# A change to a kernel

A Trainium2 kernel in raw Bass. Each change is traced through the code before it is run; then its result is given, and at the end why.

## The inputs

From the reference program:

~~~python
D_MODEL = 1024
BATCH = 1
SEQ = 256
DEPTH = 2
N_EVEN = (DEPTH + 1) // 2
N_ODD = DEPTH // 2
BLOCK = 128
EPS = 1e-6
MLA_HEADS = 8
MLA_NOPE = 64
MLA_ROPE = 32
MLA_V = 64
MLA_Q_RANK = 256
MLA_KV_RANK = 128
ROPE_THETA = 10000.0
DIL_HEADS = 8
DIL_HD = 64
DIL_PATTERNS = ((128, 1), (512, 4), (2048, 16))
DIFF_HEADS = 4
DIFF_HD = 64
SB_HEADS = 8
SB_HD = 64
REL_BUCKETS = 32
REL_MAX_DIST = 2048
REL_MAPS = 8
D_FF = 2816
N_EXPERTS = 8
TOP_K = 2
D_FF_EXPERT = 3584
MLA_IN = MLA_Q_RANK + MLA_KV_RANK + MLA_ROPE
EVEN_IN = MLA_IN + 3 * DIL_HEADS * DIL_HD
EVEN_MIX = MLA_HEADS * MLA_V + DIL_HEADS * DIL_HD
DIFF_W = DIFF_HEADS * 2 * DIFF_HD
ODD_IN = 3 * DIFF_W + 3 * SB_HEADS * SB_HD
ODD_MIX = DIFF_W + SB_HEADS * SB_HD
kernel_name = 'hybrid_mla_dilated_diff_stickbreak_moe'
F32 = jnp.float32
~~~

The reference program's inputs, by name, type and shape:

~~~text
x: float32 [1, 256, 1024]
c: float32 [1, 1024]
rel_bias: float32 [32, 8]
ada_mix_w: float32 [2, 1024, 3072]
ada_mix_b: float32 [2, 3072]
mix_pre_g: float32 [2, 1024]
mix_post_g: float32 [2, 1024]
ada_ffn_w: float32 [2, 1024, 3072]
ada_ffn_b: float32 [2, 3072]
ffn_pre_g: float32 [2, 1024]
ffn_post_g: float32 [2, 1024]
e_w_in: float32 [1, 1024, 1952]
e_q_norm_g: float32 [1, 256]
e_w_uq: float32 [1, 256, 768]
e_kv_norm_g: float32 [1, 128]
e_w_ukv: float32 [1, 128, 1024]
e_w_out: float32 [1, 1024, 1024]
ffn_w_gate: float32 [1, 1024, 2816]
ffn_w_up: float32 [1, 1024, 2816]
ffn_w_down: float32 [1, 2816, 1024]
o_w_in: float32 [1, 1024, 3072]
diff_lq1: float32 [1, 64]
diff_lk1: float32 [1, 64]
diff_lq2: float32 [1, 64]
diff_lk2: float32 [1, 64]
diff_sub_g: float32 [1, 128]
o_w_out: float32 [1, 1024, 1024]
router_w: float32 [1, 1024, 8]
router_b: float32 [1, 8]
moe_w_gate: float32 [1, 8, 1024, 3584]
moe_w_up: float32 [1, 8, 1024, 3584]
moe_w_down: float32 [1, 8, 3584, 1024]
~~~

## The kernel

This version passes the check below. Parts that the changes do not touch are left out, as marked.

~~~python
import math
from contextlib import ExitStack
import numpy as np
import concourse.bass as bass
from concourse import mybir
F32 = mybir.dt.float32
F32R = mybir.dt.float32r
I32 = mybir.dt.int32
U32 = mybir.dt.uint32
ACT = mybir.ActivationFunctionType
ALU = mybir.AluOpType
AX = mybir.AxisListType
# ... lines 13 to 15 left out
KT = D // P
# ... lines 17 to 25 left out
D_FF, D_FFE, NE = 2816, 3584, 8
FB = 256
# ... lines 28 to 38 left out
DENSE0 = EVEN_OUT0 + 4
DENSE_NB = D_FF // FB
ODD_IN0 = DENSE0 + 3 * DENSE_NB
ODD_OUT0 = ODD_IN0 + 12
MOE0 = ODD_OUT0 + 4
MOE_NB = D_FFE // FB
PIECES = 3 * KT
ACT_PIECES = 15
CREDIT = 8
# ... lines 48 to 82 left out
def build(nc, A, out):
# ... lines 84 to 133 left out
    x_hi, x_lo = sb("x_hi", [P, KT, S], F32R, ff), sb("x_lo", [P, KT, S], F32R, ff)
# ... lines 135 to 156 left out
    mod_ps, mod_used, mod_ready, gate_ps, gate_sb = (sem(n) for n in ("mod_ps", "mod_used", "mod_ready", "gate_ps", "gate_sb"))
# ... lines 158 to 173 left out
    class FfnSems:
        def __init__(self, name):
            self.x_hi, self.x_lo = ([sem(f"{name}_{n}{c}") for c in range(2)] for n in ("x_hi", "x_lo"))
            self.w_hi, self.w_lo, self.half_used = (sem(f"{name}_{n}") for n in ("w_hi", "w_lo", "half_used"))
            self.gu, self.silu, self.prod, self.hT_ps, self.h_hi, self.h_lo, self.down = (
                [sem(f"{name}_{n}{c}") for c in range(2)]
                for n in ("gu", "silu", "prod", "hT_ps", "h_hi", "h_lo", "down"))
    dense_s, moe_s = FfnSems("dense"), FfnSems("moe")
    pick_ready, pick_g_ready, pick_gT_ps, pick_gT_sb = sem("pick_ready"), sem("pick_g_ready"), sem("pick_gT_ps"), sem("pick_gT_sb")
    gath_ps, ytok_dve, ytok_act = ([sem(f"{n}{c}") for c in range(2)] for n in ("gath_ps", "ytok_dve", "ytok_act"))
    x_tok_dve, x_tok_act, x_tok_dve1, x_tok_act1 = (sem(n) for n in ("x_tok_dve", "x_tok_act", "x_tok_dve1", "x_tok_act1"))
    x_tok_mul = [sem(f"x_tok_mul{c}") for c in range(2)]
    scat_ps, y_added = sem("scat_ps"), sem("y_added")
# ... lines 187 to 202 left out
    def with_second(eng, flag, work, skipped):
        if flag is None:
            work()
            return
        with eng.If(flag > 0):
            work()
        with eng.Else():
            for s in skipped:
                eng.sem_inc(s, 1)
# ... lines 212 to 267 left out
    def _(sp):
        sp.dma_start(c_col[:], A["c_cols"]).then_inc(c_in, 16)
        def slot_free(n):
# ... lines 271 to 273 left out
            for lo, hi, s, before in ((0, EVEN_IN0, ada_unit_used, 0), (EVEN_IN0, GATE0, even_unit_used, 0),
                                      (GATE0, EVEN_UP0, ada_unit_used, ADA_UNITS), (EVEN_UP0, DENSE0, even_unit_used, 6),
                                      (ODD_IN0, MOE0, odd_unit_used, 0)):
                if lo <= old < hi:
                    sp.wait_ge(s, before + old - lo + 1)
            if DENSE0 <= old < ODD_IN0:
                sp.wait_ge(dense_s.w_lo, CREDIT + old - DENSE0 + 1)
# ... lines 281 to 314 left out
        def ffn_loads(u0, nb, w_gate, w_up, w_down, lo_done, older, e=None):
            more = 0 if e is None else e * (3 * nb)
            gate = w_gate.rearrange("o (k p) f -> (o p) k f", p=P)
            up = w_up.rearrange("o (k p) f -> (o p) k f", p=P)
            down = w_down.rearrange("o (g k p) d -> (o p) g k d", p=P, k=2)
            def free(idx, it):
                sp.wait_ge(lo_done, more + it * 6 + (CREDIT + idx + 1 - RING))
            def gate_up(idx, b, half, it=0):
                r = ring[(u0 + idx) % RING][:].rearrange("p (k n) -> p k n", k=4)
                s = landed[(u0 + idx) % RING]
                c0 = b * FB
                k0 = 4 * half
                src_g, src_u = gate[:, k0:k0 + 4, bass.ds(c0, FB)], up[:, k0:k0 + 4, bass.ds(c0, FB)]
                free(idx, it)
                sp.dma_start(r[:, :, 0:FB], src_g).then_inc(s, 16)
                sp.dma_start(r[:, :, FB:2 * FB], src_u).then_inc(s, 16)
            def down_rows(idx, b, it=0):
                r = ring[(u0 + idx) % RING][:].rearrange("p (k n) -> p k n", k=2)
                s = landed[(u0 + idx) % RING]
                src = down[:, bass.ds(b, 1), :, :].rearrange("p o k d -> p (o k) d")
# ... lines 335 to 337 left out
            def step(s, idx, it=0):
                gate_up(idx, s + 1, 0, it)
                gate_up(idx + 1, s + 1, 1, it)
                down_rows(idx + 2, s, it)
            older(1)
            gate_up(0, 0, 0)
            older(2)
            gate_up(1, 0, 1)
            older(6)
            step(0, 2)
            turns = (nb - 2) // 2
            with sp.Fori(0, turns) as it:
                step(2 * it + 1, 5, it)
                step(2 * it + 2, 8, it)
            for s in range(1 + 2 * turns, nb - 1):
                step(s, 2 + 3 * s)
            down_rows(3 * nb - 1, nb - 1)
        ffn_loads(DENSE0, DENSE_NB, A["ffn_w_gate"], A["ffn_w_up"], A["ffn_w_down"], dense_s.w_lo,
                  lambda i: sp.wait_ge(even_unit_used, 6 + DENSE0 - EVEN_UP0 - 6 + i))
# ... lines 357 to 360 left out
        with sp.Fori(0, NE) as e:
            ex = [A[n][0][bass.ds(e, 1)] for n in ("moe_w_gate", "moe_w_up", "moe_w_down")]
            ffn_loads(MOE0, MOE_NB, *ex, moe_s.w_lo, lambda i: sp.wait_ge(odd_unit_used, MOE0 - ODD_IN0 - 6 + i), e)
# ... lines 364 to 408 left out
    def _(pe):
        mm = nc.tensor.matmul
        for f in (dense_s, moe_s):
            for s in (f.half_used, *f.gu, *f.hT_ps, *f.down):
# ... lines 413 to 548 left out
        pe.wait_ge(rope_ready, 1)
        def even_maps(i):
            if i < DIL_H:
                r = slice(64 * (i % 2), 64 * (i % 2) + HD)
                return [(qT2[r, i // 2, :], kT2[r, i // 2, :])]
            return [(qT[0:QK, i - DIL_H, :], kT[0:QK, i - DIL_H, :])]
        H0 = DIL_H + MLA_H
        for i in range(H0 + 3):
            if i < H0:
                softmax_head(i, even_maps(i), 1)
            if 2 <= i < H0 + 2:
                transpose_head(i - 2, 2)
            if i >= 3:
                h = i - 3
                v = v2 if h < DIL_H else v1
                values(h, 4, slice(64 * (h % 2), 64 * (h % 2) + HD), v[:, :, (h % 8) * HD:(h % 8 + 1) * HD])
        def out_projection(u0, used):
            for n in range(4):
                tokens(u0 + n, n, oT).then_inc(used, 1)
        pe.wait_ge(o_sb, H0)
        gate(0)
        out_projection(EVEN_OUT0, even_unit_used)
        shift_scale(1)
# ... lines 572 to 578 stand in the diff
                pe.wait_ge(f.w_hi, un + (CREDIT + 1))
                pe.wait_ge(f.w_lo, un + (CREDIT + 1))
            def gate_up(un, blk):
                def chunk(c):
                    pe.wait_ge(f.prod[c], blk + CREDIT)
                    for k in range(KT):
                        t = k // 4
                        if k % 4 == 0:
                            w_ready(un + t)
                        wh = w_hi[t][:, (k % 4) * 512:(k % 4 + 1) * 512]
                        wl = w_lo[t][:, (k % 4) * 512:(k % 4 + 1) * 512]
                        xh, xl = x_hi[:, k, c * P:(c + 1) * P], x_lo[:, k, c * P:(c + 1) * P]
                        mm(ps[:, c, :], xh, wh, start=(k == 0), stop=False)
                        mm(ps[:, c, :], xl, wh, start=False, stop=False)
                        last = mm(ps[:, c, :], xh, wl, start=False, stop=(k == KT - 1))
                        if c == 0 and k == 3:
                            last.then_inc(f.half_used, 1)
                    return last
                with_second(pe, flag, lambda: chunk(1).then_inc(f.gu[1], 1), [f.gu[1]])
                chunk(0).then_inc(f.gu[0], 1)
            def hidden_T(blk):
                def chunk(c):
                    pe.wait_ge(f.prod[c], blk + (CREDIT + 1))
                    pe.wait_ge(f.h_lo[c], blk + CREDIT)
                    for i in range(2):
                        last = nc.tensor.transpose(ps[:, 2 + c, i * P:(i + 1) * P], prod[:, c, i * P:(i + 1) * P], k_ident[:])
                    last.then_inc(f.hT_ps[c], 1)
                with_second(pe, flag, lambda: chunk(1), [f.hT_ps[1]])
                chunk(0)
            def down(un, blk, first=False, final=False):
                if first and y_free:
                    y_free()
                def chunk(c):
                    pe.wait_ge(f.h_hi[c], blk + (CREDIT + 1))
                    pe.wait_ge(f.h_lo[c], blk + (CREDIT + 1))
                    w_ready(un)
                    for i in range(2):
                        hh, hl = h_hi[:, c, i * P:(i + 1) * P], h_lo[:, c, i * P:(i + 1) * P]
                        for n in range(2):
                            o = ps[:, 4 + 2 * c + n, :]
                            wh = w_hi[2][:, i * D + n * 512:i * D + (n + 1) * 512]
                            wl = w_lo[2][:, i * D + n * 512:i * D + (n + 1) * 512]
                            mm(o, hh, wh, start=(first and i == 0), stop=False, skip_group_check=True)
                            mm(o, hl, wh, start=False, stop=False, skip_group_check=True)
                            last = mm(o, hh, wl, start=False, stop=(final and i == 1), skip_group_check=True)
                    return last
                with_second(pe, flag, lambda: chunk(1).then_inc(f.down[1], 1), [f.down[1]])
                chunk(0).then_inc(f.down[0], 1)
            def step(s, idx, it=0, first=False):
                gate_up(un0 + 6 * it + idx, blk0 + s + 1)
                down(un0 + 6 * it + idx + 2, blk0 + s, first)
                hidden_T(blk0 + s + 1)
            gate_up(un0, blk0)
            if between:
# ... lines 633 to 648 stand in the diff
        for i in range(12):
            bank = i % 8
            if i == 2:
                pe.wait_ge(gate_sb, 3)
            if i >= 8:
                pe.wait_ge(proj_dve, 6 + (i - 8) // 2 + 1)
                pe.wait_ge(proj_act, 6 + (i - 8) // 2 + 1)
            (tokens(ODD_IN0 + i, bank, hT) if i in (4, 5, 10, 11) else features(ODD_IN0 + i, bank)).then_inc(odd_unit_used, 1)
        pe.wait_ge(proj_dve, 12)
        pe.wait_ge(proj_act, 12)
        first_head[0] = H0
        for j in range(DIFF_H + 3):
            i = H0 + j
            if j < DIFF_H:
                softmax_head(i, [(qT[64 * m:64 * m + HD, j, :], kT[64 * m:64 * m + HD, j, :]) for m in range(2)], 2)
            if 2 <= j < DIFF_H + 2:
                transpose_head(i - 2, 4)
            if j >= 3:
                values(i - 3, 6, slice(0, P), v1[:, :, (j - 3) * P:(j - 2) * P])
        def sb_qk(h):
            r = slice(64 * (h % 2), 64 * (h % 2) + HD)
            return qT2[r, h // 2, :], kT2[r, h // 2, :]
        for p in range(PAIRS + 2):
# ... lines 672 to 728 left out
        pe.wait_ge(gate_sb, 4)
        def gather(s):
            for j in range(KT):
                for c in range(2):
                    last = mm(ps[:, j // 4, (j % 4) * P:(j % 4 + 1) * P], xn[:, c, j * P:(j + 1) * P],
                              pick[:, c, s * P:(s + 1) * P], start=(c == 0), stop=(c == 1))
            last.then_inc(gath_ps[s], 1)
        def gather_second(flag, n):
            def work():
                pe.wait_ge(x_tok_dve, n + 1)
                pe.wait_ge(x_tok_act, n + 1)
                gather(1)
            with_second(pe, flag, work, [gath_ps[1]])
# ... lines 742 to 747 left out
        def scatter(flag, n):
            pe.wait_ge(pick_gT_sb, n + 1)
            for s in (ytok_dve[0], ytok_act[0]):
                pe.wait_ge(s, n + (CREDIT + 1))
            def out(chunks):
                for c in range(2):
                    for half in range(2):
                        for s in chunks:
                            last = mm(ps[:, 4 + 2 * c + half, :], pick_gT[:, s, c * P:(c + 1) * P],
                                      y_tok[:, s, half * 512:(half + 1) * 512], start=(s == chunks[0]), stop=(s == chunks[-1]))
                last.then_inc(scat_ps, 1)
            with pe.If(flag > 0):
                for s in (ytok_dve[1], ytok_act[1]):
                    pe.wait_ge(s, n + (CREDIT + 1))
                out([0, 1])
            with pe.Else():
                out([0])
        def flag_at(i):
            return pe.value_load(two_chunks[0:1, i], min_val=0, max_val=1)
        pe.wait_ge(route_ready, 1)
        pe.wait_ge(pick_ready, 1)
        gather(0)
        gather_second(flag_at(slice(1, 2)), 0)
        with pe.Fori(0, NE) as e:
            last_flag, flag, next_flag = (flag_at(bass.ds(e + i, 1)) for i in range(3))
            pe.wait_ge(moe_s.h_lo[0], e * MOE_NB + CREDIT)
# ... lines 774 to 784 stand in the diff
        scatter(flag_at(slice(NE, NE + 1)), NE)
    @block.scalar
    def _(act):
        chain = Chain(act, act_chain)
        do = nc.scalar.activation
        for f in (dense_s, moe_s):
            for s in (f.w_hi, *f.silu, *f.h_hi, *f.x_hi):
                act.sem_inc(s, CREDIT)
        for s in ytok_act:
            act.sem_inc(s, CREDIT)
        for dst, src in EARLY_LOADS:
            act.dma_start(dst, src).then_inc(early_in, 16)
        def load_rows(m):
            act.dma_start(gate_row[:], A["ada_b"][m:m + 1, 2 * D:3 * D].partition_broadcast(P)).then_inc(rows_in, 16)
            act.dma_start(post_row[:], A["post_g"][m:m + 1, :].partition_broadcast(P)).then_inc(rows_in, 16)
        def sqrt_table():
            do(table[:], k_ones[:, 0:1], ACT.Sqrt)
        def prenorm(m):
            for c in range(2):
                if m > 0:
                    act.wait_ge(x_new, 2 * (m - 1) + c + 1)
                last = do(xn[:, c, :], x_sb[:, c, :], ACT.Square, accum_out=ssq[:, c:c + 1])
            last.then_inc(ssq_ready, 1)
# ... lines 808 to 872 left out
            if i < H0:
                exps(i, 1)
            if 2 <= i < H0 + 2:
                pT_copy(i - 2, 2)
            if i >= 3:
                h = i - 3
                act.wait_ge(o_ps, h + 1)
                rows = slice(64 * (h % 2), 64 * (h % 2) + HD)
                chunk = 4 + h // 2 if h < DIL_H else (h - DIL_H) // 2
                do(oT[rows, chunk, :], ps[rows, 4 + h % 2, 0:S], ACT.Copy).then_inc(o_sb, 1)
        def out_squares(used, n0, after=None):
            sqrt_table()
            for n in range(4):
                act.wait_ge(used, n0 + n + 1)
                for c in range(2):
                    last = do(xn[:, c, n * UCOL:(n + 1) * UCOL], ps[:, n, c * UCOL:(c + 1) * UCOL], ACT.Square,
                              accum_out=y_ssq[:, c, n:n + 1])
                last.then_inc(y_squared, 1)
                if after:
                    after(n)
            rsqrt_act(rs_v[:], rs_r[:])
        def next_input(m):
            act.wait_ge(y_gated, m)
# ... lines 896 to 902 stand in the diff
                Unit(u0 + idx).wait(act, uses + it)
                act.wait_ge((f.half_used, f.gu[0], f.down[0])[t], blk + CREDIT)
                do(w_hi[t][:], ring[(u0 + idx) % RING][:], ACT.Copy).then_inc(f.w_hi, 1)
            def silu(blk):
                def chunk(c):
                    act.wait_ge(f.gu[c], blk + (CREDIT + 1))
                    act.wait_ge(f.prod[c], blk + CREDIT)
                    do(g_silu[:, c, :], ps[:, c, 0:FB], ACT.Silu).then_inc(f.silu[c], 1)
                with_second(act, flag, lambda: chunk(1), [f.silu[1]])
                chunk(0)
            def hidden(blk):
                def chunk(c):
                    act.wait_ge(f.hT_ps[c], blk + (CREDIT + 1))
                    act.wait_ge(f.down[c], blk + CREDIT)
                    do(h_hi[:, c, :], ps[:, 2 + c, 0:FB], ACT.Copy).then_inc(f.h_hi[c], 1)
                with_second(act, flag, lambda: chunk(1), [f.h_hi[1]])
                chunk(0)
            def step(s, idx, it=0):
                hi(0, idx, blk0 + s + 1, it)
                silu(blk0 + s)
                hi(1, idx + 1, blk0 + s + 1, it)
                hidden(blk0 + s)
                hi(2, idx + 2, blk0 + s, it)
            if e is not None:
                hi(0, 0, blk0)
                hi(1, 1, blk0)
            if between:
                between()
            step(0, 2)
            turns = (nb - 2) // 2
            with act.Fori(0, turns) as it:
                step(2 * it + 1, 5, it)
# ... lines 935 to 943 stand in the diff
                do(w_hi[n][:], ring[(DENSE0 + n) % RING][:], ACT.Copy).then_inc(dense_s.w_hi, 1)
        out_squares(even_unit_used, 10, first_weights)
        next_input(1)
        act.wait_ge(hT_dve, 2)
        act.wait_ge(hT_act, 2)
        do(x_hi[:], hT[:], ACT.Copy).then_inc(dense_s.x_hi[0], 1)
        ffn(dense_s, DENSE0, DENSE_NB)
        sqrt_table()
        act.wait_ge(dense_s.down[0], CREDIT + DENSE_NB)
        act.wait_ge(dense_s.down[1], CREDIT + DENSE_NB)
        do(xn[:, 0, :], ps[:, 4:6, :], ACT.Square, accum_out=ssq[:, 0:1]).then_inc(y_squared, 1)
        act.wait_ge(y_half, 1)
        do(xn[:, 1, :], ps[:, 6:8, :], ACT.Square, accum_out=ssq[:, 1:2]).then_inc(ssq_ready, 1)
        rsqrt_act(rs_v[:], rs_r[:])
        bias_tiles(act, 1)
        next_input(2)
        for i in range(1, 12, 2):
            act.wait_ge(odd_unit_used, i + 1)
            bank = ps[:, i % 8, :]
            if i in (5, 11):
                do((v1 if i == 5 else v2)[:, :, S:2 * S], bank, ACT.Copy).then_inc(proj_act, 1)
            else:
                dst = {1: qT, 3: kT, 7: qT2, 9: kT2}[i]
# ... lines 967 to 983 left out
                t, b0 = sc[:, p % 2, :, :], 4 * (p % 2)
                act.wait_ge(z_ps, p + 1)
                if p >= 2:
                    act.wait_ge(a_ps, p - 1)
                chain.link(do(t, ps[:, b0:b0 + 2, 0:TRI], ACT.Abs))
                chain.link(do(t, t, ACT.Exp, scale=-1.0))
                do(t, t, ACT.Ln, bias=1.0).then_inc(z_ln, 1)
            if p == 0:
                for first in (True, False):
                    wide_rsqrt_act(lat_v[:, 0:4, :], lat_t[:, 0:4, :], lat_r[:, 0:4, :], first)
            if 1 <= p <= PAIRS:
                act.wait_ge(a_sb, p)
                w = pr[:, (p - 1) % 2, :, :]
                do(w, w, ACT.Exp).then_inc(w_sb, 1)
            if p >= 2:
                act.wait_ge(so_ps, p - 1)
                for i in range(2):
                    rows = slice(64 * i, 64 * i + HD)
                    last = do(oT[rows, 4 + p - 2, :], ps[rows, 6 + i, 0:S], ACT.Copy)
                last.then_inc(so_sb, 1)
        out_squares(odd_unit_used, 12)
        next_input(3)
# ... lines 1006 to 1012 stand in the diff
            for j in range(4, KT):
# ... lines 1014 to 1024 stand in the diff
            do(pick_gT[:], ps[:, 2, :], ACT.Copy).then_inc(pick_gT_sb, 1)
            def chunk(c):
                act.wait_ge(moe_s.down[c], n * MOE_NB + CREDIT)
                do(y_tok[:, c, 512:D], ps[:, 5 + 2 * c, :], ACT.Copy).then_inc(ytok_act[c], 1)
            with_second(act, flag, lambda: chunk(1), [ytok_act[1]])
            chunk(0)
        def flag_at(i):
# ... lines 1032 to 1042 stand in the diff
        act.wait_ge(y_added, NE + 2)
        for c in range(2):
            last = do(y_tok[:, c, :], y_sb[:, c, :], ACT.Square, accum_out=ssq[:, c:c + 1])
        last.then_inc(ssq_ready, 1)
        rsqrt_act(rs_v[:], rs_r[:])
    @block.vector
    def _(dve):
        chain = Chain(dve, dve_chain)
        v = nc.vector
        for f in (dense_s, moe_s):
            for s in (f.w_lo, *f.prod, *f.h_lo, *f.x_lo):
                dve.sem_inc(s, CREDIT)
        for s in ytok_dve:
            dve.sem_inc(s, CREDIT)
        def normalise(m, ready=False):
            if not ready:
                ssq_count[0] += 1
                dve.wait_ge(ssq_ready, ssq_count[0])
            mean_dve([(ssq[:], D, rs_v[:])])
            rsqrt_dve(dve, chain, rs_v[:], rs_t[:], rs_r[:])
        ssq_count = [0]
        def prenorm(m):
            normalise(m)
# ... lines 1066 to 1073 left out
        def gate(m):
# ... lines 1075 to 1077 left out
            v.tensor_tensor(gate_row[:], o, gate_row[:], ALU.add).then_inc(gate_sb, 1)
            dve.wait_ge(gate_sb, m + 1)
# ... lines 1080 to 1181 left out
        def gated_columns(used, n0, squared, after=None):
            for n in range(4):
                dve.wait_ge(used, n0 + n + 1)
                dve.wait_ge(y_squared, squared + n + 1)
                w = slice(n * UCOL, (n + 1) * UCOL)
                last = v.tensor_tensor(y_sb[:, :, w], ps[:, n, :].rearrange("p (c n) -> p c n", c=2),
                                       gate_row[:, w].unsqueeze(1).to_broadcast([P, 2, UCOL]), ALU.mult)
                if n == 3:
                    last.then_inc(y_gated, 1)
                if after:
                    after(n)
        def residual(m, gated, parts):
            if parts:
                chain.link(v.tensor_reduce(ssq[:], y_ssq[:], AX.X, ALU.add))
            normalise(m, ready=parts)
            dve.wait_ge(y_gated, m + 1)
            for c in range(2):
                v.scalar_tensor_tensor(out=x_sb[:, c, :], in0=gated[:, c, :], scalar=rs_r[:, c:c + 1], in1=x_sb[:, c, :],
                                       op0=ALU.mult, op1=ALU.add).then_inc(x_new, 1)
            dve.wait_ge(x_new, 2 * (m + 1))
        def next_input(m):
            residual(m - 1, y_sb, m != 2)
            prenorm(m)
# ... lines 1205 to 1211 stand in the diff
                dve.wait_ge(f.w_hi, un0 + 6 * it + (idx + CREDIT + 1))
                v.tensor_tensor(w_lo[t][:], ring[(u0 + idx) % RING][:], w_hi[t][:].bitcast(F32), ALU.subtract).then_inc(f.w_lo, 1)
            def product(blk):
                def chunk(c):
                    dve.wait_ge(f.silu[c], blk + (CREDIT + 1))
                    dve.wait_ge(f.hT_ps[c], blk + CREDIT)
                    v.tensor_tensor(prod[:, c, :], ps[:, c, FB:2 * FB], g_silu[:, c, :], ALU.mult).then_inc(f.prod[c], 1)
                with_second(dve, flag, lambda: chunk(1), [f.prod[1]])
                chunk(0)
            def hidden(blk):
                def chunk(c):
                    dve.wait_ge(f.h_hi[c], blk + (CREDIT + 1))
                    v.tensor_tensor(h_lo[:, c, :], ps[:, 2 + c, 0:FB], h_hi[:, c, :].bitcast(F32), ALU.subtract).then_inc(f.h_lo[c], 1)
                with_second(dve, flag, lambda: chunk(1), [f.h_lo[1]])
                chunk(0)
            def step(s, idx, it=0, added=None):
                lo(0, idx, it)
                product(blk0 + s)
                lo(1, idx + 1, it)
                if added:
                    added()
                hidden(blk0 + s)
                lo(2, idx + 2, it)
            if e is not None:
                lo(0, 0)
                lo(1, 1)
            if between:
                between()
            step(0, 2, added=added)
            turns = (nb - 2) // 2
            with dve.Fori(0, turns) as it:
                step(2 * it + 1, 5, it)
# ... lines 1244 to 1252 stand in the diff
                v.tensor_tensor(w_lo[n - 1][:], ring[(DENSE0 + n - 1) % RING][:], w_hi[n - 1][:].bitcast(F32),
                                ALU.subtract).then_inc(dense_s.w_lo, 1)
        gated_columns(even_unit_used, 10, 0, first_weights)
        next_input(1)
        dve.wait_ge(dense_s.x_hi[0], CREDIT + 1)
        v.tensor_tensor(x_lo[:], hT[:], x_hi[:].bitcast(F32), ALU.subtract).then_inc(dense_s.x_lo[0], 1)
        gate(1)
        ffn(dense_s, DENSE0, DENSE_NB)
        dve.wait_ge(dense_s.down[0], CREDIT + DENSE_NB)
        dve.wait_ge(dense_s.down[1], CREDIT + DENSE_NB)
        v.tensor_tensor(y_sb[:, 1, :], ps[:, 6:8, :].rearrange("p b n -> p (b n)"), gate_row[:], ALU.mult).then_inc(y_half, 1)
        dve.wait_ge(y_squared, 5)
        v.tensor_tensor(y_sb[:, 0, :], ps[:, 4:6, :].rearrange("p b n -> p (b n)"), gate_row[:], ALU.mult).then_inc(y_gated, 1)
        next_input(2)
        gate(2)
        for i in range(0, 12, 2):
            dve.wait_ge(odd_unit_used, i + 1)
            bank = ps[:, i % 8, :]
            if i in (4, 10):
                v.tensor_copy((v1 if i == 4 else v2)[:, :, 0:S], bank).then_inc(proj_dve, 1)
            elif i == 6:
                v.tensor_scalar(qT2[:, 0:2, :], bank, HD ** -0.5, None, ALU.mult).then_inc(proj_dve, 1)
            else:
# ... lines 1276 to 1326 left out
        v.memset(y_sb[:], 0.0).then_inc(y_added, 1)
        dve.wait_ge(y_added, 1)
# ... lines 1329 to 1346 left out
        chain.link(v.tensor_tensor(r_w1[:], r_e[:], r_w0[:], ALU.mult))
        for c in range(2):
            chain.mark(v.tensor_scalar(r_m0[:, c, :], r_m0[:, c, :], r_w0[:, c:c + 1], None, ALU.mult))
        chain.wait()
        for c in range(2):
            chain.mark(v.scalar_tensor_tensor(out=gate_of[:, c, 1:1 + NE], in0=r_m1[:, c, :], scalar=r_w1[:, c:c + 1], in1=r_m0[:, c, :],
                                              op0=ALU.mult, op1=ALU.add))
        chain.wait()
        dve.wait_ge(router_mask, 1)
        dve.wait_ge(pos_ps, 1)
        chain.mark(v.scalar_tensor_tensor(out=slot_of[:, :, 1:1 + NE], in0=ps[:, 1, 0:2 * NE].rearrange("p (c n) -> p c n", c=2),
                                          scalar=1.0, in1=r_mask[:], op0=ALU.add, op1=ALU.mult))
        chain.mark(v.tensor_scalar(two_chunks[0:1, 1:1 + NE], ps[0:1, 1, 2 * NE:3 * NE], P + 0.5, None, ALU.is_gt))
        chain.wait()
        v.tensor_scalar(slot_of[:], slot_of[:], -1.0, None, ALU.add).then_inc(route_ready, 1)
        dve.wait_ge(route_ready, 1)
        def picks(col):
            for c in range(2):
                last = v.tensor_scalar(pick[:, c, :], k_iota[:], slot_of[:, c, col], None, ALU.is_equal)
            last.then_inc(pick_ready, 1)
        def last_picks(n, col):
            dve.wait_ge(pick_gT_ps, n + CREDIT)
            for c in range(2):
# ... lines 1370 to 1376 stand in the diff
            t = x_tok[:, 0:4, :]
            v.tensor_tensor(t, ps[:, 0, :].rearrange("p (j n) -> p j n", j=4), mod_scale[:, 3, 0:4].unsqueeze(2).to_broadcast([P, 4, P]),
# ... lines 1379 to 1391 stand in the diff
                dve.wait_ge(scat_ps, n + CREDIT)
                v.tensor_copy(y_tok[:, c, 0:512], ps[:, 4 + 2 * c, :]).then_inc(ytok_dve[c], 1)
            with_second(dve, flag, lambda: chunk(1), [ytok_dve[1]])
            chunk(0)
        def add_scattered(n):
            dve.wait_ge(scat_ps, n + (CREDIT + 1))
            dve.wait_ge(y_added, n + 1)
            for c in range(2):
                last = v.tensor_tensor(y_sb[:, c, :], ps[:, 4 + 2 * c:6 + 2 * c, :].rearrange("p b n -> p (b n)"), y_sb[:, c, :], ALU.add)
            last.then_inc(y_added, 1)
        def flag_at(i):
# ... lines 1403 to 1415 stand in the diff
        add_scattered(NE)
        dve.wait_ge(y_added, NE + 2)
        for c in range(2):
            last = v.tensor_tensor(xn[:, c, :], y_sb[:, c, :], gate_row[:], ALU.mult)
        last.then_inc(y_gated, 1)
        residual(3, xn, False)
    ctx.close()
def kernel(**inputs):
    import concourse.bacc as bacc
    from concourse.bass_utils import run_bass_kernel_spmd
    nc = bacc.Bacc("TRN2", target_bir_lowering=False, num_devices=1)
    arrays = {name: np.ascontiguousarray(inputs[name]) for name in _INS}
    for name, mix, ffn in (("ada_w", "ada_mix_w", "ada_ffn_w"), ("ada_b", "ada_mix_b", "ada_ffn_b"),
                           ("pre_g", "mix_pre_g", "ffn_pre_g"), ("post_g", "mix_post_g", "ffn_post_g")):
        a, b = np.asarray(inputs[mix]), np.asarray(inputs[ffn])
        arrays[name] = np.stack([a[0], b[0], a[1], b[1]])
    def columns(a, lead=0):
        a = np.asarray(a)
        a = a.reshape(a.shape[:lead] + (a.shape[lead] // P, P) + a.shape[lead + 1:])
        return np.ascontiguousarray(np.moveaxis(a, lead + 1, 0))
    arrays["c_cols"] = columns(inputs["c"][0])
    arrays["ada_b_cols"] = columns(arrays["ada_b"][:, 0:2 * D], 1)
    arrays["pre_cols"] = columns(arrays["pre_g"], 1)
# ... lines 1439 to 1449 left out
~~~

## The check

Each version is built for the chip and then run in the instruction-level simulator with its race detector on. The run must end, and the outputs must be finite and agree with the reference within bounds. A version can fail by a data race, a semaphore race, a deadlock, NaN or inf, wrong values, a read of memory that it has not written, or a refusal by the build. The simulator fills memory that was never written with NaN and refuses most reads of bytes that still belong to an earlier tile. The race detector takes semaphore waits and drains, with what follows from them, as order. Queue order serves between TensorE's matmuls and transposes, except in the row-tile case below; on another engine it does not order a compute instruction's write after an earlier compute instruction's read, whatever the distance. It also counts as data races, when nothing orders them, two engines on one PSUM bank and 32-partition quadrant, reads included; two matmuls from different row tiles of one tiling mode into one bank and quadrant; and two Pool instructions in which different Q7 cores both read or both write the same 16 partitions, the cores being counted from each operand's start partition. A wait on an engine's compute instruction covers its earlier compute instructions. Most reads of SBUF or PSUM bytes last written under another tensor's name are refused, padding included.

## Change 1, to the kernel above

~~~diff
--- before.py
+++ after.py
@@ -572,7 +572,7 @@
         transposes(1)
         pe.wait_ge(gate_sb, 1)
         gate(1)
-        def ffn(f, u0, nb, flag=None, e=None, between=None, y_free=None):
+        def ffn(f, u0, nb, flag=None, e=None, between=None, y_free=None, fetch_next=None, fetched=None):
             blk0 = 0 if e is None else e * nb
             un0 = 0 if e is None else e * (3 * nb)
             def w_ready(un):
@@ -633,16 +633,26 @@
                 between()
             hidden_T(blk0)
             step(0, 2, first=True)
-            turns = (nb - 2) // 2
+            turns = (nb - 3) // 2
             with pe.Fori(0, turns) as it:
                 step(2 * it + 1, 5, it)
                 step(2 * it + 2, 8, it)
-            for s in range(1 + 2 * turns, nb - 1):
+            for s in range(1 + 2 * turns, nb - 2):
                 step(s, 2 + 3 * s)
-            return lambda: down(un0 + 3 * nb - 1, blk0 + nb - 1, final=True)
+            s = nb - 2
+            if fetch_next:
+                fetch_next()
+                down(un0 + 3 * s + 4, blk0 + s)
+                fetched()
+                gate_up(un0 + 3 * s + 2, blk0 + s + 1)
+            else:
+                gate_up(un0 + 3 * s + 2, blk0 + s + 1)
+                down(un0 + 3 * s + 4, blk0 + s)
+            hidden_T(blk0 + s + 1)
+            down(un0 + 3 * nb - 1, blk0 + nb - 1, final=True)
         pe.wait_ge(dense_s.x_hi[0], CREDIT + 1)
         pe.wait_ge(dense_s.x_lo[0], CREDIT + 1)
-        ffn(dense_s, DENSE0, DENSE_NB, y_free=lambda: pe.wait_ge(gate_sb, 2))()
+        ffn(dense_s, DENSE0, DENSE_NB, y_free=lambda: pe.wait_ge(gate_sb, 2))
         modulation(2)
         transposes(2)
         wait_hT(2)
@@ -774,11 +784,14 @@
             pick_gates_T(e)
             for s in (moe_s.x_hi[0], moe_s.x_lo[0], moe_s.x_hi[1], moe_s.x_lo[1]):
                 pe.wait_ge(s, e + (CREDIT + 1))
-            last_down = ffn(moe_s, MOE0, MOE_NB, flag, e, between=lambda: scatter(last_flag, e),
-                            y_free=lambda: pe.wait_ge(y_added, e + 2))
-            pe.wait_ge(pick_ready, e + 2)
-            gather(0)
-            last_down()
+            def fetch_next():
+                pe.wait_ge(pick_ready, e + 2)
+                gather(0)
+            def fetched():
+                pe.wait_ge(x_tok_dve, e + 2)
+                pe.wait_ge(x_tok_act, e + 2)
+            ffn(moe_s, MOE0, MOE_NB, flag, e, between=lambda: scatter(last_flag, e),
+                y_free=lambda: pe.wait_ge(y_added, e + 2), fetch_next=fetch_next, fetched=fetched)
             gather_second(next_flag, e + 1)
         pe.wait_ge(moe_s.h_lo[0], NE * MOE_NB + CREDIT)
         pick_gates_T(NE)
@@ -896,7 +909,7 @@
             load_rows(m)
             prenorm(m)
             modulated(m)
-        def ffn(f, u0, nb, flag=None, e=None, between=None):
+        def ffn(f, u0, nb, flag=None, e=None, between=None, fetch_next=None):
             blk0 = 0 if e is None else e * nb
             uses = 0 if e is None else e * (3 * nb // RING)
             def hi(t, idx, blk, it=0):
@@ -935,9 +948,11 @@
                 step(2 * it + 2, 8, it)
             for s in range(1 + 2 * turns, nb - 1):
                 step(s, 2 + 3 * s)
+            if fetch_next:
+                fetch_next()
+            hi(2, 3 * nb - 1, blk0 + nb - 1)
             silu(blk0 + nb - 1)
             hidden(blk0 + nb - 1)
-            hi(2, 3 * nb - 1, blk0 + nb - 1)
         def first_weights(n):
             if n < 2:
                 Unit(DENSE0 + n).wait(act)
@@ -1006,7 +1021,7 @@
         act.wait_ge(router_sub, 1)
         do(r_e[:], r_e[:], ACT.Exp).then_inc(router_exp, 1)
         def gathered(s, n):
-            own, other = ((x_tok_act, x_tok_dve), (x_tok_act1, x_tok_dve1))[s]
+            own = (x_tok_act, x_tok_act1)[s]
             act.wait_ge(gath_ps[s], n + (CREDIT + 1))
             act.wait_ge(moe_s.x_lo[0], n + (CREDIT + s))
             act.wait_ge(moe_s.x_lo[1], n + CREDIT)
@@ -1014,11 +1029,17 @@
                 last = do(x_tok[:, j, :], ps[:, 1, (j - 4) * P:(j - 3) * P], ACT.Identity,
                           scale=mod_scale[:, 3, j:j + 1], bias=mod_shift[:, 3, j:j + 1])
             last.then_inc(own, 1)
+        def split(s, n):
+            own, other = ((x_tok_act, x_tok_dve), (x_tok_act1, x_tok_dve1))[s]
+            act.wait_ge(moe_s.gu[0], n * MOE_NB + CREDIT)
             act.wait_ge(own, n + 1)
             act.wait_ge(other, n + 1)
             do(x_hi[:, :, s * P:(s + 1) * P], x_tok[:], ACT.Copy).then_inc(moe_s.x_hi[s], 1)
         def gathered_second(flag, n):
-            with_second(act, flag, lambda: gathered(1, n), [x_tok_act1, moe_s.x_hi[1]])
+            def work():
+                gathered(1, n)
+                split(1, n)
+            with_second(act, flag, work, [x_tok_act1, moe_s.x_hi[1]])
         def last_outputs(flag, n):
             act.wait_ge(pick_gT_ps, n + (CREDIT + 1))
             act.wait_ge(scat_ps, n + CREDIT)
@@ -1032,11 +1053,13 @@
             return act.value_load(two_chunks[0:1, i], min_val=0, max_val=1)
         act.wait_ge(route_ready, 1)
         gathered(0, 0)
+        split(0, 0)
         gathered_second(flag_at(slice(1, 2)), 0)
         with act.Fori(0, NE) as e:
             last_flag, flag, next_flag = (flag_at(bass.ds(e + i, 1)) for i in range(3))
-            ffn(moe_s, MOE0, MOE_NB, flag, e, between=lambda: last_outputs(last_flag, e))
-            gathered(0, e + 1)
+            ffn(moe_s, MOE0, MOE_NB, flag, e, between=lambda: last_outputs(last_flag, e),
+                fetch_next=lambda: gathered(0, e + 1))
+            split(0, e + 1)
             gathered_second(next_flag, e + 1)
         last_outputs(flag_at(slice(NE, NE + 1)), NE)
         sqrt_table()
@@ -1205,7 +1228,7 @@
             shift_scale(m)
             modulated(m)
         gate(0)
-        def ffn(f, u0, nb, flag=None, e=None, between=None, added=None):
+        def ffn(f, u0, nb, flag=None, e=None, between=None, added=None, fetch_next=None):
             blk0 = 0 if e is None else e * nb
             un0 = 0 if e is None else e * (3 * nb)
             def lo(t, idx, it=0):
@@ -1244,9 +1267,11 @@
                 step(2 * it + 2, 8, it)
             for s in range(1 + 2 * turns, nb - 1):
                 step(s, 2 + 3 * s)
+            if fetch_next:
+                fetch_next()
+            lo(2, 3 * nb - 1)
             product(blk0 + nb - 1)
             hidden(blk0 + nb - 1)
-            lo(2, 3 * nb - 1)
         def first_weights(n):
             if 1 <= n < 3:
                 dve.wait_ge(dense_s.w_hi, CREDIT + n)
@@ -1370,7 +1395,7 @@
                 last = v.tensor_scalar(pick_g[:, c, :], k_iota[:], slot_of[:, c, col], gate_of[:, c, col], ALU.is_equal, ALU.mult)
             last.then_inc(pick_g_ready, 1)
         def gathered(s, n):
-            own, other = ((x_tok_dve, x_tok_act), (x_tok_dve1, x_tok_act1))[s]
+            own = (x_tok_dve, x_tok_dve1)[s]
             dve.wait_ge(gath_ps[s], n + (CREDIT + 1))
             dve.wait_ge(moe_s.x_lo[0], n + (CREDIT + s))
             dve.wait_ge(moe_s.x_lo[1], n + CREDIT)
@@ -1379,13 +1404,18 @@
                             ALU.mult).then_inc(x_tok_mul[s], 1)
             dve.wait_ge(x_tok_mul[s], n + 1)
             v.tensor_tensor(t, t, mod_shift[:, 3, 0:4].unsqueeze(2).to_broadcast([P, 4, P]), ALU.add).then_inc(own, 1)
+        def split(s, n):
+            own, other = ((x_tok_dve, x_tok_act), (x_tok_dve1, x_tok_act1))[s]
             dve.wait_ge(own, n + 1)
             dve.wait_ge(other, n + 1)
             dve.wait_ge(moe_s.x_hi[s], n + (CREDIT + 1))
             v.tensor_tensor(x_lo[:, :, s * P:(s + 1) * P], x_tok[:], x_hi[:, :, s * P:(s + 1) * P].bitcast(F32),
                             ALU.subtract).then_inc(moe_s.x_lo[s], 1)
         def gathered_second(flag, n):
-            with_second(dve, flag, lambda: gathered(1, n), [x_tok_mul[1], x_tok_dve1, moe_s.x_lo[1]])
+            def work():
+                gathered(1, n)
+                split(1, n)
+            with_second(dve, flag, work, [x_tok_mul[1], x_tok_dve1, moe_s.x_lo[1]])
         def last_outputs(flag, n):
             def chunk(c):
                 dve.wait_ge(moe_s.down[c], n * MOE_NB + CREDIT)
@@ -1403,13 +1433,15 @@
             return dve.value_load(two_chunks[0:1, i], min_val=0, max_val=1)
         picks(slice(1, 2))
         gathered(0, 0)
+        split(0, 0)
         gathered_second(flag_at(slice(1, 2)), 0)
         with dve.Fori(0, NE) as e:
             last_flag, flag, next_flag = (flag_at(bass.ds(e + i, 1)) for i in range(3))
             last_picks(e, bass.ds(e, 1))
             picks(bass.ds(e + 2, 1))
-            ffn(moe_s, MOE0, MOE_NB, flag, e, between=lambda: last_outputs(last_flag, e), added=lambda: add_scattered(e))
-            gathered(0, e + 1)
+            ffn(moe_s, MOE0, MOE_NB, flag, e, between=lambda: last_outputs(last_flag, e), added=lambda: add_scattered(e),
+                fetch_next=lambda: gathered(0, e + 1))
+            split(0, e + 1)
             gathered_second(next_flag, e + 1)
         last_picks(NE, slice(NE, NE + 1))
         last_outputs(flag_at(slice(NE, NE + 1)), NE)
~~~

### Trace

**Step 1. The hunks in order.**
- PE `ffn` signature gains `fetch_next` and `fetched`.
- PE `ffn` tail: `turns` becomes `(nb - 3) // 2`, block nb-2 is peeled and the last `down` runs inline. It touches banks 0 to 7, `gu`, `down`, `hT_ps` and `x_tok_*`.
- The dense call loses its trailing `()`.
- The PE expert loop moves `gather(0)` (banks 0 and 1, `gath_ps[0]`) ahead of block nb-2's `down`, with new waits on `x_tok_dve` and `x_tok_act`.
- ACT `ffn`: signature; `fetch_next` after the steps; `hi(2, 3 * nb - 1, ...)` before the last `silu`.
- ACT `gathered` is divided: `gathered` fills `x_tok`, and `split` writes `x_hi` after a new wait on `moe_s.gu[0]`. Calls follow.
- DVE: the same three alterations, with `lo(2, 3 * nb - 1)` ahead of the last `product` and `split` writing `x_lo`.

**Step 2. Loop counts on PE.** Dense has nb = 2816/256 = 11, so turns = 4: the loop covers s = 1 to 8, `range(9, 9)` is empty, and s = 9 is peeled. MoE has nb = 14, so turns = 5: the loop covers s = 1 to 10, `range(11, 12)` gives s = 11, and s = 12 is peeled. The peeled block uses units 3s+2 = 38, 39 for `gate_up` and 3s+4 = 40 for `down`, as `step(s, 2 + 3 * s)` would. The final `down` takes 41. Every block appears once, and ACT and DVE still run s = 0 to 12 plus the tail.

**Step 3. Dense tail.** PE issues gate_up(10), down(9), hidden_T(10), down(10). ACT's moved `hi(2, 32, 10)` waits `down[0] >= 10 + CREDIT`, which down(9) supplies. Can down(9) depend on something ACT now issues later? It needs `h_hi` and `h_lo` of block 9, made by `hidden(9)` inside ACT and DVE step(9), and unit 31, also from that step. All precede the moved line. DVE's `lo(2, 32)` waits `w_hi`, so the overwrite of `w_lo[2]` follows down(9) through ACT's wait. `silu(10)` and `product(10)` follow without a cycle.

**Step 4. MoE tail, deadlock, expert e = 0.** PE: step(11) = gate_up(12), down(11), hidden_T(12). Then `pick_ready >= 2`, gather(0), down(12), `x_tok_dve >= 2` and `x_tok_act >= 2`, gate_up(13), hidden_T(13), down(13).

ACT: step(12) = hi 38 (`half_used` from gate_up(12)), silu(12), hi 39 (`gu[0]` of block 12), hidden(12) (hidden_T(12), down(11)), hi 40 (down(11)). None needs anything PE issues after the gather. Then `gathered(0, 1)` waits `gath_ps[0] >= 1 + 9 = 10`. With credit 8, the opening gather(0) makes 9 and this one 10; the credit itself sits in left-out lines.

DVE step(12) needs the same PE events plus ACT's `w_hi`, `silu` and `h_hi`. `picks(e + 2)` ran before its `ffn`, so `pick_ready` is 2. Both gathered halves raise `x_tok_*` to 2 and PE goes on. ACT's `hi(2, 41, 13)` needs down(12), which PE issues before `fetched`, and down(12) needs only block 12's hidden values and unit 40. No circle forms, and e = 7 repeats it with `x_tok_* >= 9`.

**Step 5. Do banks 0 and 1 stay exclusive?** Before gather(0), the last users are silu(12) and product(12). hidden_T(12) waits `f.prod[c]` at 12 + 9 (plus 14e) for each active chunk, and `product` waits on `silu`, so both readers are finished. If flag is 0, gate chunk 1 never wrote bank 1 in this expert; its previous readers, ACT's gathered(0, e) or, where the expert before had two chunks, that expert's silu(13) and product(13) of chunk 1, finished before PE passed `x_hi[0]` and `x_lo[0]`.

After the gather, DVE reads bank 0 and ACT bank 1. gate_up(13) writes them only after `fetched()`, whose two counters are incremented by the last instructions reading those banks; DVE's bank read is its first multiply, which `x_tok_mul` orders before the add. down(12) between them writes banks 4 to 7.

Then gather_second writes banks 0 and 1 again after hidden_T(13) has waited on prod of block 13. Its own `x_tok` waits are already met, but they are no longer what protects those banks; hidden_T(13) closes that gap.

**Step 6. PSUM bits.** The Trainium skill says a `first_mm` matmul clears bits over its own 2 KiB bank only. gather(0) starts in banks 0 and 1, and gate_up(13) opens with `start=(k == 0)` in each bank. The running sums in banks 4 to 7 are untouched, so moving the gather between down(11) and down(12) costs no partial sum.

**Step 7. Could `x_hi` and `x_lo` be replaced while gate_up(13) reads them?** This is the main hazard, because the gather now precedes that block and `gath_ps` no longer implies the end of its reads. ACT `split` waits `gu[0] >= n * MOE_NB + CREDIT`; for n = 1 that is 22, the fourteenth block's increment. `gu[0]` comes from `chunk(0)`, issued after `chunk(1)` on PE, so both column halves are covered. DVE writes `x_lo` only after `x_hi[s] >= n + 9`, which inherits the order. For n = 0 the wait is met by credit, and the earlier dense reads are ordered by ACT's `gath_ps[0]` wait, PE having issued dense first. Closed for both halves.

**Step 8. `x_tok` reuse.** gathered(0, e+1) now runs inside the expert. Earlier readers are the two splits of expert e. It waits `x_lo[0] >= e + 1 + 8` and `x_lo[1] >= e + 1 + 8`, both reached by the splits of e or by the skip increment. `x_lo` follows `x_hi`, so ACT's own read is covered as well as DVE's; queue order is not relied on. gathered(1, n) needs `x_lo[0] >= n + 9`, after split(0, n). The halves written by the other engine are awaited through `own` and `other` in `split`. `own` in `gathered` and `own, other` in `split` are both defined.

**Step 9. Weights and skipped increments.** `w_hi[2]` unit 41 is written after down(12), and hi 38/39 were consumed by neither down. The next expert's `hi(0, 0)` still waits `half_used` of block 13. SP frees follow `w_lo` in unchanged unit order, so the ring sees no difference. The Else lists still hold `x_tok_act1, x_hi[1]` and `x_tok_mul[1], x_tok_dve1, x_lo[1]`, matching what gathered plus split increment.

**Step 10. Later order.** At the next loop head `pick_gates_T` comes after the inline last `down`, as earlier. `last_outputs` waits `down[c]` at n*14 + 8, still all fourteen. Final writes to `xn` follow `scat_ps`, which PE signals after every gather. New operands: none; only waits and moved instructions, each counter having a single producer per position.

**Step 11. Forecast.** No fault remains. The riskiest new access is the overwrite of `x_hi` after an early gather, closed by `act.wait_ge(moe_s.gu[0], n * MOE_NB + CREDIT)`; next is gate_up(13) over banks 0 and 1, closed by the two waits in `fetched`. What stays unseen are left-out lines such as the credit loop for `gath_ps`. The version should pass.

Verdict before the run: it passes the check (chance of passing: 92 in 100).

### Result

The version passed the check.

## Why change 1 passed

A near version deadlocked:

~~~text
DeadlockException: Deadlock detected!
simulate(): machine quiescent with 5 timeline(s) still parked — deadlock:
  Core 0: PE waits for DVE, DVE waits for PE.
  The program has branches, so an instruction said to be still to come may never run.
  Core 0: PE is stuck at I-3230 (EventSemaphore, just before kernel.py:604): moe_prod0 (Sem215) is 21 and must be >= 22. DVE I-5369 (TensorTensor, kernel.py:1241) adds 1 on each pass of its loop, and DVE is stuck in that loop at I-5508; 3 more instructions would add to it.
[cut]
~~~

From that version to this one:

~~~diff
--- before.py
+++ after.py
@@ -634,5 +634,5 @@
             hidden_T(blk0)
             step(0, 2, first=True)
-            turns = (nb - 2) // 2
+            turns = (nb - 3) // 2
             with pe.Fori(0, turns) as it:
                 step(2 * it + 1, 5, it)
@@ -1022,5 +1022,5 @@
         do(r_e[:], r_e[:], ACT.Exp).then_inc(router_exp, 1)
         def gathered(s, n):
-            own, other = ((x_tok_act, x_tok_dve), (x_tok_act1, x_tok_dve1))[s]
+            own = (x_tok_act, x_tok_act1)[s]
             act.wait_ge(gath_ps[s], n + (CREDIT + 1))
             act.wait_ge(moe_s.x_lo[0], n + (CREDIT + s))
@@ -1396,5 +1396,5 @@
             last.then_inc(pick_g_ready, 1)
         def gathered(s, n):
-            own, other = ((x_tok_dve, x_tok_act), (x_tok_dve1, x_tok_act1))[s]
+            own = (x_tok_dve, x_tok_dve1)[s]
             dve.wait_ge(gath_ps[s], n + (CREDIT + 1))
             dve.wait_ge(moe_s.x_lo[0], n + (CREDIT + s))
~~~

The easiest place to break was the peeled block on PE: block nb-2 must be issued once. With `turns = (nb - 3) // 2` and nb = 14, the loop covers s = 1 to 10, the `range` adds 11, and the tail issues 12 after `fetch_next()`.

The near version kept `(nb - 2) // 2`, which is 6, so its loop also ran step(12), ending in `hidden_T` of block 13. For the first expert that waits `f.prod[c]` at 13 + 9 = 22. The message shows `moe_prod0` at 21, which is 8 credits plus blocks 0 to 12. DVE runs the product of block 13 only after `gathered(0, e + 1)`, which waits for `gath_ps[0]`; PE issues that gather after its loop. The DVE instruction at I-5508 is not printed, so that wait is the likely one. The dense pass, nb = 11, gets 4 turns from either formula, which is why only the MoE pass stuck.

The rule comes from the code: a producer's queue must issue the gather before it waits on work queued behind that gather's consumer. `fetched()` then holds `gate_up` off banks 0 and 1, and the `gu[0]` wait in `split` keeps `x_hi` until the last block's reads end. The two hunks on `own` drop an unused name.

On a chip. No chip run of this version is shown, and a pass in the simulator leaves that open.

The trace in hindsight. Step 2 decided it: MoE turns 5, s = 1 to 10, then 11, then the peeled 12, each block once. Step 4 follows the circle that the near version closed: DVE's gather wait comes before the product of block 13, and PE issues the gather before `hidden_T(13)`. Steps 5, 7 and 8 close the bank, `x_hi`/`x_lo` and `x_tok` reuse by printed waits. The credit for `gath_ps` in step 4 stands in left-out lines, as steps 4 and 11 say, and step 10 leans on `pick_gates_T`, also left out; the simulator's pass settles both doubts for the checker only.

To carry over. When a loop's last iteration is peeled so that another engine's hand-off can go between its parts, recount the trips for every caller's block count, odd and even, and check that no wait inside the loop needs work queued behind that hand-off.
